# A change to a kernel

A Trainium2 kernel in Tile. Each change is traced through the code before it is run; then its result is given, and at the end why.

## The inputs

From the reference program:

~~~python
D_MODEL = 1024
BATCH = 1
SEQ = 512
DEPTH = 2
GRID_W = 64
CTX_LEN = 256
EPS = 1e-6
FOURIER_HEADS = 4
FOURIER_HEAD_DIM = D_MODEL // 8
FOURIER_WIDTH = FOURIER_HEADS * FOURIER_HEAD_DIM
HEAD_DIM = 64
N_Q_HEADS = (D_MODEL // 2) // HEAD_DIM
N_KV_HEADS = 2
GQA_GROUP = N_Q_HEADS // N_KV_HEADS
ATTN_WIDTH = N_Q_HEADS * HEAD_DIM
KV_WIDTH = N_KV_HEADS * HEAD_DIM
Q_END = FOURIER_WIDTH + ATTN_WIDTH
IN_WIDTH = Q_END + 2 * KV_WIDTH
MIX_WIDTH = FOURIER_WIDTH + ATTN_WIDTH
WINDOW = 128
BLOCK = 128
ROPE_THETA = 10000.0
POOL_WINDOWS = (2, 4, 8, 16)
POOL_GROUP = D_MODEL // len(POOL_WINDOWS)
FFN_HIDDEN = ((-(-8 * D_MODEL // 3)) + 255) // 256 * 256
N_EVEN = (DEPTH + 1) // 2
N_ODD = DEPTH // 2
kernel_name = "hybrid_fourier_window_pool_dit"
_drawn_inputs = setup_inputs
def setup_inputs(seed: int = 0) -> dict:
    key = jax.random.key(seed)
    ks = jax.random.split(key, 18)
    f32 = jnp.float32
    def nrm(k, shape, s=1.0):
        return s * jax.random.normal(k, shape, f32)
    return {
        'x': nrm(ks[0], (BATCH, SEQ, D_MODEL)),
        'c': nrm(ks[1], (BATCH, D_MODEL)),
        'ctx': nrm(ks[2], (BATCH, CTX_LEN, D_MODEL)),
        'c_ctx': nrm(ks[3], (D_MODEL,)),
        'ada_w': nrm(ks[4], (DEPTH, D_MODEL, 6 * D_MODEL), 0.5 * D_MODEL ** -0.5),
        'ada_b': nrm(ks[5], (DEPTH, 6 * D_MODEL), 0.02),
        'norm_mix_g': 1.0 + nrm(ks[6], (DEPTH, D_MODEL), 0.05),
        'norm_ffn_g': 1.0 + nrm(ks[7], (DEPTH, D_MODEL), 0.05),
        'mix_in_w': nrm(ks[8], (N_EVEN, D_MODEL, IN_WIDTH), D_MODEL ** -0.5),
        'mix_out_w': nrm(ks[9], (N_EVEN, MIX_WIDTH, D_MODEL), MIX_WIDTH ** -0.5),
        'attn_sink': nrm(ks[10], (N_EVEN, N_Q_HEADS), 0.5),
        'pool_w': nrm(ks[11], (N_ODD, len(POOL_WINDOWS), POOL_GROUP, POOL_GROUP), POOL_GROUP ** -0.5),
        'pool_scale': 1.0 + nrm(ks[12], (N_ODD, D_MODEL), 0.1),
        'ffn_w1': nrm(ks[13], (DEPTH, D_MODEL, FFN_HIDDEN), D_MODEL ** -0.5),
        'ffn_w3': nrm(ks[14], (DEPTH, D_MODEL, FFN_HIDDEN), D_MODEL ** -0.5),
        'ffn_w2': nrm(ks[15], (DEPTH, FFN_HIDDEN, D_MODEL), FFN_HIDDEN ** -0.5),
        'final_g': 1.0 + nrm(ks[16], (D_MODEL,), 0.05),
    }
def setup_inputs(seed=0):
    import zlib
    import numpy as np
    out = dict(_drawn_inputs(seed))
    spreads = {}
    factors = {'ctx': 3.798, 'norm_mix_g': 3.625, 'norm_ffn_g': 2.669, 'attn_sink': 8.0}
    for name, (base, spread) in spreads.items():
        noise = np.random.default_rng([zlib.crc32(name.encode()), seed]).standard_normal(out[name].shape)
        drawn = base * np.exp(spread * noise) if base else spread * noise
        out[name] = __import__('jax').numpy.asarray(drawn.astype(out[name].dtype))
    for name, factor in factors.items():
        out[name] = (out[name] * factor).astype(out[name].dtype)
    return out
~~~

## The kernel

This version passes the check below.

~~~python
from contextlib import ExitStack
import concourse.bass as bass
import concourse.tile as tile
from concourse import mybir
from concourse.masks import make_identity
from concourse._compat import with_exitstack
F32 = mybir.dt.float32
F32R = mybir.dt.float32r
BF16 = mybir.dt.bfloat16
AF = mybir.ActivationFunctionType
ALU = mybir.AluOpType
AX = mybir.AxisListType
PSUM = bass.MemoryType.PSUM
P = 128
T = 512
L = 256
KT = 8
D = 1024
NHID = 22
GROUPS = [(0, 8), (8, 8), (16, 6)]
EPS = 1e-6
WINS = (2, 4, 8, 16)
NEG = -1e38
TC_ARGS = {}
@with_exitstack
def kernel_body(
    ctx: ExitStack,
    tc: tile.TileContext,
    xT: bass.AP,
    cond: bass.AP,
    condR: bass.AP,
    ctxT: bass.AP,
    adaP: bass.AP,
    adaR: bass.AP,
    adaB: bass.AP,
    gains: bass.AP,
    sink: bass.AP,
    wa: bass.AP,
    wf: bass.AP,
    wo: bass.AP,
    wp: bass.AP,
    w1: bass.AP,
    w3: bass.AP,
    w2a: bass.AP,
    w2b: bass.AP,
    rope: bass.AP,
    dft: bass.AP,
    band: bass.AP,
    outT: bass.AP,
):
    nc = tc.nc
    cp = ctx.enter_context(tc.tile_pool(name="cp", bufs=1))
    wp_ = ctx.enter_context(tc.tile_pool(name="wp", bufs=3))
    mm = ctx.enter_context(tc.tile_pool(name="mm", bufs=3, space=PSUM))
    fl = ctx.enter_context(tc.tile_pool(name="fl", bufs=1, space=PSUM))
    ss = ctx.enter_context(tc.tile_pool(name="ss", bufs=2, space=PSUM))
    def act(out, in_, func=AF.Copy, **kw):
        return nc.scalar.activation(out=out, in_=in_, func=func, **kw)
    def f32(ap):
        return ap.bitcast(F32)
    cond_sb = cp.tile([P, KT, 2], F32, name="cond_sb")
    nc.sync.dma_start(out=cond_sb, in_=cond)
    h = cp.tile([P, KT, T], F32, name="h")
    for i in range(4):
        nc.sync.dma_start(out=h[:, 2 * i:2 * i + 2, :], in_=xT[:, 2 * i:2 * i + 2, :])
    adaB_sb = cp.tile([P, 2, 48], F32, name="adaB_sb")
    nc.sync.dma_start(out=adaB_sb, in_=adaB)
    g_sb = cp.tile([P, 6, KT], F32, name="g_sb")
    nc.sync.dma_start(out=g_sb, in_=gains)
    sink_sb = cp.tile([P, 8], F32, name="sink_sb")
    nc.sync.dma_start(out=sink_sb, in_=sink)
    ones = cp.tile([P, P], F32, name="ones")
    nc.vector.memset(ones, 1.0)
    eps = cp.tile([P, 1], F32, name="eps")
    nc.vector.memset(eps, EPS)
    ident = cp.tile([P, P], F32, name="ident")
    make_identity(nc, ident)
    identb = cp.tile([P, P], BF16, name="identb")
    nc.vector.tensor_copy(identb, ident)
    mask_f = wp_.tile([P, 2, P], F32, tag="whi", bufs=3, name="mask_f")
    nc.vector.memset(mask_f, 0.0)
    nc.gpsimd.affine_select(out=mask_f[:, 0, :], in_=mask_f[:, 0, :], pattern=[[1, P]],
                            compare_op=ALU.is_ge, fill=NEG, base=0, channel_multiplier=-1)
    nc.gpsimd.affine_select(out=mask_f[:, 1, :], in_=mask_f[:, 1, :], pattern=[[-1, P]],
                            compare_op=ALU.is_ge, fill=NEG, base=0, channel_multiplier=1)
    mask = cp.tile([P, 2, P], BF16, name="mask")
    nc.vector.tensor_copy(mask, mask_f)
    nsink = cp.tile([P, 8], F32, name="nsink")
    nc.vector.tensor_scalar_mul(nsink, sink_sb, -1.0)
    condB = cp.tile([P, D], F32, name="condB")
    nc.sync.dma_start(out=condB, in_=condR)
    act(condB, condB, AF.Silu)
    def raw_tile(n, name):
        return wp_.tile([P, n], F32, tag="raw", bufs=4, name=name)
    alt = {"pool": None, "n": 0}
    def load_split(src, n, name):
        raw = raw_tile(n, name + "_r")
        nc.sync.dma_start(out=raw, in_=src)
        pool, t = wp_, ""
        if alt["pool"] is not None:
            alt["n"] += 1
            if alt["n"] % 2 == 0:
                pool, t = alt["pool"], "2"
        hi = pool.tile([P, n], F32R, tag="whi" + t, bufs=3, name=name + "_h")
        act(hi, raw)
        lo = pool.tile([P, n], F32R, tag="wlo" + t, bufs=3, name=name + "_l")
        nc.vector.tensor_tensor(lo, raw, f32(hi), op=ALU.subtract)
        return hi, lo
    def passes(acc, w, m, start, stop):
        (wh, wl), (mh, ml) = w, m
        nc.tensor.matmul(acc, wh, mh, start=start, stop=False)
        nc.tensor.matmul(acc, wl, mh, start=False, stop=False)
        nc.tensor.matmul(acc, wh, ml, start=False, stop=stop)
    def ada_load(src, alloc):
        units = []
        for u in range(4):
            units.append(alloc())
            nc.sync.dma_start(out=units[-1], in_=src[:, 2 * u:2 * u + 2, :].rearrange("p k c -> p (k c)"))
        return units
    def ada_cols(rows, ps, ps2, nt, ncond):
        act(rows, ps)
        for t in range(nt):
            nc.tensor.transpose(ps2[:, t * P:(t + 1) * P], rows[:, t * P:(t + 1) * P], ident)
        red = cp.tile([P, nt, ncond], F32, tag=f"adared{nt}", bufs=2, name="red")
        v = ps2.rearrange("p (t g c) -> p t c g", t=nt, g=4, c=32)[:, :, 0:ncond, :]
        nc.vector.tensor_reduce(out=red, in_=v, op=ALU.add, axis=AX.X)
        return red
    ada = [cp.tile([P, 48], F32, name=f"ada{l}") for l in range(2)]
    def ada_cols_v(l, t0, n=8):
        for t in range(t0, t0 + n):
            r = raw_tile(1024, "ada_r")
            nc.sync.dma_start(out=r, in_=adaR[48 * l + t])
            nc.vector.scalar_tensor_tensor(out=r, in0=r, scalar=1.0, in1=condB, op0=ALU.mult, op1=ALU.mult,
                                           accum_out=ada[l][:, t:t + 1])
            if t == t0 + n - 1:
                nc.vector.tensor_tensor(ada[l][:, t0:t0 + n], ada[l][:, t0:t0 + n], adaB_sb[:, l, t0:t0 + n],
                                        op=ALU.add)
            yield
    def norm_rstd(pool, src, n, evac=False, banks=None, warm_at=1,
                  sq=("tmp", 8, "tmp", 8)):
        acc = None
        for kt in range(KT):
            s = pool.tile([P, n], F32, tag=sq[0], bufs=sq[1], name="sq") if kt else \
                pool.tile([P, n], F32, tag=sq[2], bufs=sq[3], name="sqa")
            if warm_at == KT - 1 and kt in (1, 4):
                nc.gpsimd.tensor_tensor(s, src[kt], src[kt], op=ALU.mult)
            else:
                act(s, src[kt], AF.Square)
            if kt == warm_at:
                warm = cp.tile([P, 1], F32, tag="warm", bufs=2, name="warm")
                act(warm, s[:, 0:1], AF.Sqrt)
            if acc is None:
                acc = s
            elif kt < KT - 1:
                nc.vector.tensor_tensor(acc, acc, s, op=ALU.add)
        nb = n // P
        R = 32 * nb
        ps = banks[0] if banks else mm.tile([P, 512], F32, tag="mm", name="nrm_ps")
        for m, src_ in enumerate((acc, s)):
            for b in range(nb):
                nc.tensor.matmul(ps[32 * b:32 * b + 32, 0:P], ones[:, 0:32], src_[:, b * P:(b + 1) * P],
                                 start=(m == 0), stop=(m == 1), tile_position=(0, 32 * b))
        std = cp.tile([P, P], F32, tag="std", bufs=2, name="std")
        act(std[:R], ps[:R, 0:P], AF.Sqrt, scale=1.0 / D, bias=eps[:R])
        rs = cp.tile([P, P], F32, tag="std", bufs=2, name="rs")
        nc.vector.reciprocal(out=rs[:R], in_=std[:R])
        bc = banks[1] if banks else mm.tile([P, 512], F32, tag="mm", name="bc_ps")
        for b in range(nb):
            nc.tensor.matmul(bc[:, b * P:(b + 1) * P], ident[:R, 32 * b:32 * b + 1].broadcast_to([R, P]), rs[:R],
                             start=True, stop=True)
        if not evac:
            return bc[:, :n]
        rstd = pool.tile([P, n], F32, tag="Uh" if n == T else "Ul", bufs=1, name="rstd")
        act(rstd, bc[:, :n])
        return rstd
    def norm_apply(pool, src, n, rstd, A, B, hi, lo):
        u = pool.tile([P, n], F32, tag="tmp", bufs=8, name="nrm_u")
        nc.vector.scalar_tensor_tensor(out=u, in0=src, scalar=A, in1=rstd, op0=ALU.mult, op1=ALU.mult)
        act(hi, u, AF.Identity, bias=B)
        nc.vector.scalar_tensor_tensor(out=lo, in0=u, scalar=B, in1=f32(hi), op0=ALU.add, op1=ALU.subtract)
    def scale_cols(l, t0, gi, name):
        a = cp.tile([P, KT], F32, name=name)
        nc.vector.scalar_tensor_tensor(out=a, in0=ada[l][:, t0:t0 + KT], scalar=1.0, in1=g_sb[:, gi, :],
                                       op0=ALU.add, op1=ALU.mult)
        return a
    with ExitStack() as es:
        pa = es.enter_context(tc.tile_pool(name="pa", bufs=1))
        pt = es.enter_context(tc.tile_pool(name="pt", bufs=2))
        def sl(name, n=512, dt=F32, tag="tmp", bufs=8):
            return pt.tile([P, n], dt, tag=tag, bufs=bufs, name=name)
        condS = sl("condS", n=256, tag="gr", bufs=1).rearrange("p (k c) -> p k c", k=KT)
        nc.vector.memset(condS, 0.0)
        act(condS[:, :, 0:2], cond_sb, AF.Silu)
        hv = [h[:, k, :] for k in range(KT)]
        rstd_x = norm_rstd(pt, hv, T, evac=True, warm_at=KT - 1)
        xn = []
        s1 = ss.tile([P, 1024], F32, tag="s", name="s_kv")
        s2 = ss.tile([P, 1024], F32, tag="s", name="s_cx")
        ctx_sb = [sl("ctx_sb", tag="ft", bufs=4) for _ in range(4)]
        ctx_v = [ctx_sb[k // 2][:, (k % 2) * L:(k % 2 + 1) * L] for k in range(KT)]
        XH = [sl("XH", n=4 * T, dt=F32R, tag="b8", bufs=4).rearrange("p (k t) -> p k t", k=4) for _ in range(2)]
        XL = [sl("XL", n=4 * T, dt=F32R, tag="b8", bufs=4).rearrange("p (k t) -> p k t", k=4) for _ in range(2)]
        perm_sb = pa.tile([P, P], F32, name="perm_sb")
        Ct = sl("Ct", tag="f", bufs=4)
        St = sl("St", tag="f", bufs=4)
        misc = s2[:, 512:1024]
        mcols, nu = [], [0]
        def unit():
            nu[0] += 1
            return raw_tile(512, "ada_q") if nu[0] % 3 == 0 else sl("ada_q", tag="q", bufs=8)
        adau = []
        def ada_rows(units, ps, n):
            for u, r in enumerate(units):
                for k in range(2):
                    kt = 2 * u + k
                    g = kt % 4
                    nc.tensor.matmul(ps[32 * g:32 * g + 32, :], condS[:, kt, :], r[:, k * n:(k + 1) * n],
                                     start=(kt < 4), stop=(kt >= 4), tile_position=(0, 32 * g))
        def modulation(kt):
            ps, ps2 = misc[:, 0:256], misc[:, 256:512]
            ada_rows(adau[kt], ps, 256)
            red = ada_cols(sl("rows", n=256), ps, ps2, 2, 2)
            m = cp.tile([P, 2, 2], F32, name=f"mcol{kt}")
            b = adaB_sb[:, 0, kt:kt + 9:8]
            nc.vector.tensor_tensor(m, red, b.unsqueeze(2).broadcast_to([P, 2, 2]), op=ALU.add)
            a = cp.tile([P, 2], F32, name=f"acol{kt}")
            nc.vector.tensor_scalar(a, m[:, 1, :], 1.0, g_sb[:, 0, kt:kt + 1], op0=ALU.add, op1=ALU.mult)
            mcols.append((a, m))
        wkv = []
        war = []
        def load_kt(kt):
            raw = sl("wa_r", n=774, tag="d3", bufs=8)[:, 0:768]
            adau.append(ada_load(adaP[kt], unit))
            nc.sync.dma_start(out=raw, in_=wa[kt])
            war.append(raw)
        def project_x(kt):
            raw = war[kt]
            a, m = mcols[kt]
            xh, xl = XH[kt // 4][:, kt % 4, :], XL[kt // 4][:, kt % 4, :]
            norm_apply(pt, h[:, kt, :], T, rstd_x, a[:, 0:1], m[:, 0, 0:1], xh, xl)
            xn.append((xh, xl))
            wh = wp_.tile([P, 512], F32R, tag="whi", bufs=3, name="wa_h")
            act(wh, raw[:, 0:512])
            wl = wp_.tile([P, 512], F32R, tag="wlo", bufs=3, name="wa_l")
            nc.vector.tensor_tensor(wl, raw[:, 0:512], f32(wh), op=ALU.subtract)
            if kt % 2 == 0:
                wkv.append([sl("wkv", n=640, dt=F32R, tag="p", bufs=10) for _ in range(2)])
            kh, kl = [t[:, (kt % 2) * 256:(kt % 2) * 256 + 256] for t in wkv[-1]]
            act(kh, raw[:, 512:768])
            nc.vector.tensor_tensor(kl, raw[:, 512:768], f32(kh), op=ALU.subtract)
            accs = [s1[:, 0:512], s1[:, 512:1024]] + qps
            for j in range(6):
                if j < 2:
                    w = (kh[:, j * P:(j + 1) * P], kl[:, j * P:(j + 1) * P])
                else:
                    w = (wh[:, (j - 2) * P:(j - 1) * P], wl[:, (j - 2) * P:(j - 1) * P])
                passes(accs[j], w, (xh, xl), kt == 0, kt == KT - 1)
        def project_ctx(kt):
            a, m = mcols[kt]
            ch, cl = sl("cnh", n=L, dt=F32R, tag="g", bufs=2), sl("cnl", n=L, dt=F32R, tag="f", bufs=4)
            norm_apply(pt, ctx_v[kt], L, rstd_c, a[:, 1:2], m[:, 0, 1:2], ch, cl)
            for j in range(2):
                c0 = (kt % 2) * 256 + j * P
                w = [t[:, c0:c0 + P] for t in wkv[kt // 2]]
                passes(s2[:, j * L:(j + 1) * L], w, (ch, cl), kt == 0 and j == 0, kt == KT - 1 and j == 1)
        for kt in range(3):
            load_kt(kt)
        modulation(0)
        qps = [mm.tile([P, 512], F32, tag="mm", name=f"q_ps{j}") for j in range(3)]
        qps.append(fl.tile([P, 512], F32, tag="fl", name="q_ps3"))
        modulation(1)
        for kt in range(KT):
            if kt + 3 < KT:
                load_kt(kt + 3)
            if kt + 2 < KT:
                modulation(kt + 2)
            project_x(kt)
            if kt == 3:
                for i in range(4):
                    nc.sync.dma_start(out=ctx_sb[i], in_=ctxT[:, 2 * i:2 * i + 2, :].rearrange("p k t -> p (k t)"))
                nc.sync.dma_start(out=perm_sb, in_=rope[:, 0:P])
                nc.sync.dma_start(out=Ct, in_=rope[:, P:P + 512])
                nc.sync.dma_start(out=St, in_=rope[:, P + 512:P + 1024])
            if kt == 5:
                rstd_c = norm_rstd(pt, ctx_v, L, evac=True, banks=(misc[:, 0:128], misc[:, 256:512]),
                                   sq=("g", 2, "f", 4))
            if kt == 6:
                for k in range(5):
                    project_ctx(k)
        for k in range(5, KT):
            project_ctx(k)
        r0s = []
        for src_ in [s1[:, 0:512]] + qps:
            r0 = sl("r_0", n=640, tag="p", bufs=10)
            act(r0[:, 0:512], src_)
            r0s.append(r0[:, 0:512])
        vt = [sl("vt"), sl("vt", n=L)]
        act(vt[0], s1[:, 512:1024])
        KH = [sl(f"KH{i}", n=774, dt=F32R, tag="d3", bufs=8) for i in range(2)]
        KL = [sl(f"KL{i}", n=774, dt=F32R, tag="d3", bufs=8) for i in range(2)]
        QS = [sl(f"QS{i}", dt=F32R, tag="q", bufs=8) for i in range(8)]
        VS = pa.tile([P, 6, 2, 64], F32, name="VS")
        def rot(r0, sw):
            nc.tensor.matmul(sw, perm_sb, r0, start=True, stop=True)
            t1 = sl("r_t1")
            nc.vector.tensor_tensor(t1, r0, Ct, op=ALU.mult)
            t2 = sl("r_t2")
            nc.vector.tensor_tensor(t2, sw, St, op=ALU.mult)
            r = sl("r_r")
            nc.vector.tensor_tensor(r, t1, t2, op=ALU.add)
            return r
        def split_k(src, c0, n):
            for kv in range(2):
                a, b = slice(64 * kv, 64 * kv + 64), slice(64 - 64 * kv, 128 - 64 * kv)
                act(KH[kv][a, c0:c0 + n], src[a, :])
                act(KH[kv][b, c0:c0 + n], src[a, :])
                nc.vector.tensor_tensor(KL[kv][a, c0:c0 + n], src[a, :], f32(KH[kv][a, c0:c0 + n]), op=ALU.subtract)
                act(KL[kv][b, c0:c0 + n], f32(KL[kv][a, c0:c0 + n]))
        swk = ss.tile([P, 1024], F32, tag="s", name="swk_ps")
        kr = rot(r0s[0], swk[:, 0:512])
        split_k(kr, 0, 512)
        act(vt[1], s2[:, 256:512])
        split_k(s2[:, 0:256], 512, 256)
        for j in range(4):
            if j % 2 == 0:
                sw2 = ss.tile([P, 1024], F32, tag="s", name="sw_ps")
            qr = rot(r0s[1 + j], sw2[:, (j % 2) * 512:(j % 2 + 1) * 512])
            for kv in range(2):
                a, b = slice(64 * kv, 64 * kv + 64), slice(64 - 64 * kv, 128 - 64 * kv)
                q = QS[4 * kv + j]
                act(q[a, :], qr[a, :])
                nc.vector.tensor_tensor(q[b, :], qr[a, :], f32(q[a, :]), op=ALU.subtract)
        for c in range(2):
            n = 4 if c == 0 else 2
            vp = mm.tile([P, 512], F32, tag="mm", name="v_ps")
            for b in range(n):
                nc.tensor.transpose(vp[:, b * P:(b + 1) * P], vt[c][:, b * P:(b + 1) * P], ident)
            act(VS[:, 4 * c:4 * c + n, :, :].rearrange("p b k d -> p (b k d)"), vp[:, :n * P])
        dh, dl = [], []
        for c0, n in ((0, 772), (772, 774)):
            dr = raw_tile(n, "dft_r")
            nc.sync.dma_start(out=dr, in_=dft[:, c0:c0 + n])
            a = sl("dh", n=774, dt=F32R, tag="d3", bufs=8)
            act(a[:, :n], dr)
            b = sl("dl", n=774, dt=F32R, tag="d3", bufs=8)
            nc.vector.tensor_tensor(b[:, :n], dr, f32(a[:, :n]), op=ALU.subtract)
            dh.append(a)
            dl.append(b)
        def dcon(t, c0, n, rows=P):
            return (dh[t][:rows, c0:c0 + n], dl[t][:rows, c0:c0 + n])
        CD, SD = dcon(0, 0, P), dcon(0, P, P)
        CE = [dcon(0, 256 + 258 * i, 258) for i in range(2)]
        SO = [dcon(1, 258 * i, 258) for i in range(2)]
        RW = dcon(1, 516, 258, rows=2)
        def fourier_in(i):
            fh, fl = load_split(wf[i], 1024, "wf")
            fp = mm.tile([P, 512], F32, tag="mm", name="f_ps")
            for kt in range(KT):
                s_ = slice(kt * P, (kt + 1) * P)
                passes(fp, (fh[:, s_], fl[:, s_]), xn[kt], kt == 0, kt == KT - 1)
            f = sl("f_sb", tag="f", bufs=4)
            act(f, fp)
            return f
        def fourier_dft(i, f):
            U = sl("U", n=514, tag="ft", bufs=4)
            nc.vector.memset(U[:, 257:259], 0.0)
            nc.vector.tensor_copy(U[:, 0:257:256], f[:, 0:257:256])
            nc.vector.tensor_tensor(U[:, 1:256], f[:, 1:256], f[:, 511:256:-1], op=ALU.add)
            nc.vector.tensor_tensor(U[:, 259:514], f[:, 1:256], f[:, 511:256:-1], op=ALU.subtract)
            uh = sl("Uh", n=514, dt=F32R, tag="Uh", bufs=1)
            act(uh, U)
            ul = sl("Ul", n=514, dt=F32R, tag="Ul", bufs=1)
            nc.vector.tensor_tensor(ul, U, f32(uh), op=ALU.subtract)
            gp = fl.tile([P, 512], F32, tag="fl", name="g_ps")
            for b in range(4):
                c0 = (0, 128, 258, 386)[b]
                passes(gp[:, b * P:(b + 1) * P], (uh[:, c0:c0 + P], ul[:, c0:c0 + P]), CD if b < 2 else SD, True, True)
            gh = sl("gh", dt=F32R, tag="g", bufs=2)
            gl = sl("gl", dt=F32R, tag="g", bufs=2)
            act(gh, gp)
            nc.vector.tensor_tensor(gl, gp, f32(gh), op=ALU.subtract)
            yield
            gq = fl.tile([P, 512], F32, tag="fl", name="gr_ps")
            passes(gq[0:2, 0:P], (uh[:, 256:258], ul[:, 256:258]), CD, True, True)
            rr = sl("rr", n=256, dt=F32R, tag="gr", bufs=1)
            rh, rl = rr[:, 0:P], rr[:, P:256]
            act(rh[0:2], gq[0:2, 0:P])
            nc.vector.tensor_tensor(rl[0:2], gq[0:2, 0:P], f32(rh[0:2]), op=ALU.subtract)
            yield
            ep = fl.tile([P, 512], F32, tag="fl", name="e_ps")
            for b in range(2):
                c = slice(b * P, (b + 1) * P)
                passes(ep[:, 0:258], (gh[:, c], gl[:, c]), CE[b], b == 0, False)
            passes(ep[:, 0:258], (rh[0:2], rl[0:2]), RW, False, True)
            e = sl("e_sb", n=258, tag="ft", bufs=4)
            act(e, ep[:, 0:258])
            yield
            op = fl.tile([P, 512], F32, tag="fl", name="o_ps")
            for b in range(2):
                c = slice((2 + b) * P, (3 + b) * P)
                passes(op[:, 0:258], (gh[:, c], gl[:, c]), SO[b], b == 0, b == 1)
            y = sl("y_sb", tag="ft", bufs=4)
            nc.vector.tensor_tensor(y[:, 0:256], e[:, 0:256], op[:, 0:256], op=ALU.subtract)
            nc.vector.tensor_tensor(y[:, 511:255:-1], e[:, 1:257], op[:, 1:257], op=ALU.add)
            act(YH[:, i, :], y)
            nc.gpsimd.tensor_tensor(YL[:, i, :], y, f32(YH[:, i, :]), op=ALU.subtract)
            yield
        us = [fourier_in(i) for i in range(4)]
        YH, YL, OH, OL = [sl(nm_, n=4 * T, dt=F32R, tag="b8", bufs=4).rearrange("p (k t) -> p k t", k=4)
                          for nm_ in ("YH", "YL", "OH", "OL")]
        def attn_scores(kv, i):
            blocks = [b for b in (i - 1, i, i + 1) if 0 <= b < 4]
            nb = len(blocks)
            b0 = blocks[0]
            lo_, hi_ = 512 - nb * P, 768
            nm = sl("nm", n=4, tag="nm", bufs=3)
            sm = sl("sm", n=4, tag="sm", bufs=3)
            Ps = []
            for j in range(4):
                hd = 4 * kv + j
                q = QS[hd][:, i * P:(i + 1) * P]
                sp = ss.tile([P, 1024], F32, tag="s", name="s_ps")
                for c, (k0, n) in ((lo_, (b0 * P, nb * P)), (512, (512, 256))):
                    nc.tensor.matmul(sp[:, c:c + n], q, KH[kv][:, k0:k0 + n], start=True, stop=False)
                    nc.tensor.matmul(sp[:, c:c + n], q, KL[kv][:, k0:k0 + n], start=False, stop=(c == 512))
                masks = [(b, 0 if b < i else 1) for b in blocks if b != i]
                for mi, (b, which) in enumerate(masks):
                    c = lo_ + (b - b0) * P
                    nc.tensor.matmul(sp[:, c:c + P], identb, mask[:, which, :], start=False,
                                     stop=(mi == len(masks) - 1))
                mx = sl("mx", n=1, tag="mx", bufs=4)
                nc.vector.tensor_reduce(out=mx, in_=sp[:, lo_:hi_], op=ALU.max, axis=AX.X)
                nc.vector.tensor_scalar(nm[:, j:j + 1], mx, -0.125, nsink[:, hd:hd + 1], op0=ALU.mult, op1=ALU.min)
                p = sl("p", n=640, tag="p", bufs=10)
                act(p[:, :hi_ - lo_], sp[:, lo_:hi_], AF.Exp, scale=0.125, bias=nm[:, j:j + 1],
                    accum_out=sm[:, j:j + 1])
                Ps.append(p)
                step()
            d4 = sl("d4", n=4, tag="d4", bufs=2)
            nc.vector.tensor_tensor(d4, nm, sink_sb[:, 4 * kv:4 * kv + 4], op=ALU.add)
            e4 = sl("e4", n=4, tag="e4", bufs=2)
            act(e4, d4, AF.Exp)
            s4 = sl("s4", n=4, tag="s4", bufs=2)
            nc.vector.tensor_tensor(s4, sm, e4, op=ALU.add)
            r4 = sl("r4", n=4, tag="r4", bufs=2)
            nc.vector.reciprocal(out=r4, in_=s4)
            for j in range(4):
                pj = Ps[j][:, :hi_ - lo_]
                if j > 1:
                    nc.vector.tensor_scalar_mul(pj, pj, r4[:, j:j + 1])
                else:
                    act(pj, pj, scale=r4[:, j:j + 1])
            return Ps, blocks
        def attn_out(i, Ps, blocks):
            kbs = blocks + [4, 5]
            ops = mm.tile([P, 512], F32, tag="mm", name="pv_ps")
            for n, kb in enumerate(kbs):
                ths = []
                for kv in range(2):
                    tp = mm.tile([P, 512], F32, tag="mm", name="t_ps")
                    for j in range(4):
                        nc.tensor.transpose(tp[:, j * P:(j + 1) * P], Ps[kv][j][:, n * P:(n + 1) * P], ident)
                    th = sl("th")
                    act(th, tp)
                    ths.append(th)
                for kv in range(2):
                    a = slice(64 * kv, 64 * kv + 64)
                    nc.tensor.matmul(ops[a, :], VS[:, kb, kv, :], ths[kv], start=(n == 0), stop=(n == len(kbs) - 1),
                                     tile_position=(0, 64 * kv))
                step()
            ov = ops.rearrange("p (j t) -> p j t", j=4)
            oh = OH[:, :, i * P:(i + 1) * P]
            act(oh, ov)
            nc.vector.tensor_tensor(OL[:, :, i * P:(i + 1) * P], ov, f32(oh), op=ALU.subtract)
        def mix_part(dt, half, mh, ml):
            wh, wl = load_split(wo[dt][:, half * 512:half * 512 + 512], 512, "wo")
            acc = (fl if half == 0 else mm).tile([P, 512], F32, tag="fl" if half == 0 else "mm", name="mo_ps")
            for k in range(4):
                s_ = slice(k * P, (k + 1) * P)
                passes(acc, (wh[:, s_], wl[:, s_]), (mh[:, k, :], ml[:, k, :]), k == 0, k == 3)
                if k == 3:
                    nc.vector.scalar_tensor_tensor(out=h[:, dt, :], in0=acc, scalar=ada[0][:, 16 + dt:17 + dt],
                                                   in1=h[:, dt, :], op0=ALU.mult, op1=ALU.add)
                yield
        def filler():
            for n in range(4):
                yield from fourier_dft(n, us[n])
            for dt in range(KT):
                yield from mix_part(dt, 0, YH, YL)
        def ada_filler():
            for t0 in (16, 24, 32):
                yield from ada_cols_v(0, t0)
        fill, fill2, nstep = filler(), ada_filler(), [0]
        def step():
            next(fill, None)
            nstep[0] += 1
            if nstep[0] % 2 == 0:
                next(fill2, None)
        pend = None
        for i in range(4):
            p0, blocks = attn_scores(0, i)
            if pend is not None:
                attn_out(*pend)
            p1, _ = attn_scores(1, i)
            pend = (i, (p0, p1), blocks)
        attn_out(*pend)
        for _ in fill:
            pass
        for _ in fill2:
            pass
        for dt in range(KT):
            for _ in mix_part(dt, 1, OH, OL):
                pass
    pf = ctx.enter_context(tc.tile_pool(name="pf", bufs=2))
    alt["pool"] = pf
    def sf(name, n=512, dt=F32, tag="tmp", bufs=8):
        return pf.tile([P, n], dt, tag=tag, bufs=bufs, name=name)
    def ada_filler1():
        for l, t0 in ((0, 40), (1, 0), (1, 8), (1, 16), (1, 24), (1, 32), (1, 40)):
            yield from ada_cols_v(l, t0)
    fill3 = ada_filler1()
    def ffn(l):
        A = scale_cols(l, 32, 2 + l, f"Af{l}")
        rstd = norm_rstd(pf, [h[:, k, :] for k in range(KT)], T)
        hn = []
        for kt in range(KT):
            hh, hl = sf("hnh", dt=F32R, tag="hn", bufs=16), sf("hnl", dt=F32R, tag="hn", bufs=16)
            norm_apply(pf, h[:, kt, :], T, rstd, A[:, kt:kt + 1], ada[l][:, 24 + kt:25 + kt], hh, hl)
            hn.append((hh, hl))
        for gi, (j0, nj) in enumerate(GROUPS):
            a = []
            for j in range(j0, j0 + nj):
                wA = load_split(w1[l, j], 1024, "w1")
                wB = load_split(w3[l, j], 1024, "w3")
                hp = ss.tile([P, 1024], F32, tag="s", name="h_ps")
                for kt in range(KT):
                    s_ = slice(kt * P, (kt + 1) * P)
                    for m, w in enumerate((wA, wB)):
                        passes(hp[:, m * 512:(m + 1) * 512], (w[0][:, s_], w[1][:, s_]), hn[kt], kt == 0, kt == KT - 1)
                si = sf("si")
                act(si, hp[:, 0:512], AF.Silu)
                av = sf("av")
                nc.vector.tensor_tensor(av, si, hp[:, 512:1024], op=ALU.mult)
                ah, al = sf("ah", dt=F32R, tag="a", bufs=20), sf("al", dt=F32R, tag="a", bufs=20)
                act(ah, av)
                nc.vector.tensor_tensor(al, av, f32(ah), op=ALU.subtract)
                a.append((ah, al))
                if l == 0:
                    for _ in range(3):
                        next(fill3, None)
            for dt in range(KT):
                src = w2a[l, gi, dt] if gi < 2 else w2b[l, dt]
                wh, wl = load_split(src, nj * P, "w2")
                acc = mm.tile([P, 512], F32, tag="mm", name="w2_ps")
                for j in range(nj):
                    s_ = slice(j * P, (j + 1) * P)
                    passes(acc, (wh[:, s_], wl[:, s_]), a[j], j == 0, j == nj - 1)
                nc.vector.scalar_tensor_tensor(out=h[:, dt, :], in0=acc, scalar=ada[l][:, 40 + dt:41 + dt],
                                               in1=h[:, dt, :], op0=ALU.mult, op1=ALU.add)
    ffn(0)
    bh = pf.tile([P, 1664], F32R, tag="bh", bufs=1, name="bh")
    bl = pf.tile([P, 1664], F32R, tag="bl", bufs=1, name="bl")
    for c in range(2):
        cs = slice(832 * c, 832 * c + 832)
        br = raw_tile(832, "band_r")
        nc.sync.dma_start(out=br, in_=band[:, cs])
        act(bh[:, cs], br)
        nc.vector.tensor_tensor(bl[:, cs], br, f32(bh[:, cs]), op=ALU.subtract)
    A1 = scale_cols(1, 8, 1, "Am1")
    G1 = cp.tile([P, KT], F32, name="G1")
    nc.vector.tensor_tensor(G1, ada[1][:, 16:24], g_sb[:, 5, :], op=ALU.mult)
    rstd = norm_rstd(pf, [h[:, k, :] for k in range(KT)], T)
    zerob = pf.tile([P, T], BF16, tag="zerob", bufs=1, name="zerob")
    nc.vector.memset(zerob, 0.0)
    for g in range(4):
        if g % 2 == 0:
            wph, wpl = load_split(wp[g // 2], 1024, "wp")
        xs = []
        for t in range(2):
            kt = 2 * g + t
            xh, xl = sf("pxh", dt=F32R, tag="hn", bufs=16), sf("pxl", dt=F32R, tag="hn", bufs=16)
            norm_apply(pf, h[:, kt, :], T, rstd, A1[:, kt:kt + 1], ada[1][:, kt:kt + 1], xh, xl)
            xs.append((xh, xl))
        zp = ss.tile([P, 1024], F32, tag="s", name="z_ps")
        zs = []
        for half in range(2):
            for b in range(2 * half, 2 * half + 2):
                acc = zp[:, b * 256:(b + 1) * 256]
                for k in range(2):
                    c0 = (g % 2) * 512 + k * 256
                    w = (wph[:, c0:c0 + 256], wpl[:, c0:c0 + 256])
                    x_ = (xs[k][0][:, b * P:(b + 1) * P], xs[k][1][:, b * P:(b + 1) * P])
                    passes(acc, x_, w, k == 0, k == 1)
            zh, zl = sf("zh", dt=F32R, tag="a", bufs=20), sf("zl", dt=F32R, tag="a", bufs=20)
            act(zh, zp[:, half * 512:half * 512 + 512])
            nc.vector.tensor_tensor(zl, zp[:, half * 512:half * 512 + 512], f32(zh), op=ALU.subtract)
            zs.append((zh, zl))
        for t in range(2):
            dt = 2 * g + t
            acc = mm.tile([P, 512], F32, tag="mm", name="pl_ps")
            nc.tensor.matmul(acc, identb, zerob, start=True, stop=False)
            for b in range(4):
                zh, zl = zs[b // 2]
                c0 = (b % 2) * 256 + t * P
                t0, t1, o0 = ((0, 136, 0), (120, 264, 136), (248, 392, 136), (376, 512, 280))[b]
                o0 += 416 * g
                bm = (bh[:, o0:o0 + t1 - t0], bl[:, o0:o0 + t1 - t0])
                passes(acc[:, t0:t1], (zh[:, c0:c0 + P], zl[:, c0:c0 + P]), bm, False, b == 3)
            nc.vector.scalar_tensor_tensor(out=h[:, dt, :], in0=acc, scalar=G1[:, dt:dt + 1],
                                           in1=h[:, dt, :], op0=ALU.mult, op1=ALU.add)
    ffn(1)
    rstd = norm_rstd(pf, [h[:, k, :] for k in range(KT)], T)
    for kt in range(KT):
        o = sf("fo", tag="fo", bufs=4)
        nc.vector.scalar_tensor_tensor(out=o, in0=h[:, kt, :], scalar=g_sb[:, 4, kt:kt + 1], in1=rstd,
                                       op0=ALU.mult, op1=ALU.mult)
        nc.sync.dma_start(out=outT[kt], in_=o)
def _host_layout(i):
    import numpy as np
    f = np.float32
    c_ = np.ascontiguousarray
    def kt_major(a):
        return c_(a.reshape(-1, P, a.shape[-1]).transpose(1, 0, 2))
    def unit(a):
        k, m = a.shape
        return c_(a.reshape(k // P, P, m // P, P).transpose(2, 1, 0, 3)).reshape(m // P, P, k)
    def cols(a):
        return c_(a.reshape(-1, P).T)
    o = {}
    o["xT"] = kt_major(i["x"][0].T)
    o["cond"] = c_(np.stack([cols(i["c"][0]), cols(i["c_ctx"])], axis=-1))
    o["condR"] = c_(np.broadcast_to(i["c"][0][None, :], (P, D)))
    o["ctxT"] = kt_major(i["ctx"][0].T)
    aw = i["ada_w"]
    a0 = aw[0].reshape(KT, P, 6144).transpose(1, 0, 2)
    o["adaP"] = c_(np.stack([np.concatenate(
        [a0[:, :, P * q:P * q + P], a0[:, :, 1024 + P * q:1024 + P * q + P]], axis=2) for q in range(KT)]))
    o["adaR"] = c_(aw.transpose(0, 2, 1)).reshape(96, P, D)
    o["adaB"] = c_(i["ada_b"].reshape(2, 48, P).transpose(2, 0, 1))
    o["gains"] = c_(np.stack([cols(i["norm_mix_g"][0]), cols(i["norm_mix_g"][1]), cols(i["norm_ffn_g"][0]),
                              cols(i["norm_ffn_g"][1]), cols(i["final_g"]), cols(i["pool_scale"][0])], axis=1))
    o["sink"] = c_(np.broadcast_to(i["attn_sink"][0][None, :], (P, 8)))
    w = i["mix_in_w"][0]
    qc = []
    for j in range(4):
        qc += [w[:, 512 + 64 * j:576 + 64 * j], w[:, 768 + 64 * j:832 + 64 * j]]
    o["wa"] = c_(np.concatenate(qc + [w[:, 1024:1152], w[:, 1152:1280]], axis=1)).reshape(KT, P, 768)
    o["wf"] = unit(w[:, 0:512])
    m = i["mix_out_w"][0]
    rows = [m[0:512]]
    for j in range(4):
        rows += [m[512 + 64 * j:576 + 64 * j], m[768 + 64 * j:832 + 64 * j]]
    o["wo"] = unit(np.concatenate(rows, axis=0))
    pw = i["pool_w"][0].reshape(2, 2, 2, P, 256)
    o["wp"] = c_(pw.transpose(0, 3, 1, 2, 4)).reshape(2, P, 1024)
    o["w1"] = c_(np.stack([unit(i["ffn_w1"][l]) for l in range(2)]))
    o["w3"] = c_(np.stack([unit(i["ffn_w3"][l]) for l in range(2)]))
    w2 = i["ffn_w2"]
    o["w2a"] = c_(np.stack([np.stack([unit(w2[l][1024 * g:1024 * g + 1024]) for g in range(2)]) for l in range(2)]))
    o["w2b"] = c_(np.stack([unit(w2[l][2048:]) for l in range(2)]))
    t = np.arange(T)
    inv = (f(10000.0) ** (-np.arange(16, dtype=f) / f(16))).astype(f)
    ang = np.concatenate([(t // 64).astype(f)[:, None] * inv[None], (t % 64).astype(f)[:, None] * inv[None]], axis=1)
    cosv, sinv = np.cos(ang).astype(f), np.sin(ang).astype(f)
    d = np.arange(P) % 64
    sign = np.where(d % 2 == 0, f(-1), f(1))
    perm = np.zeros((P, P), f)
    perm[np.arange(P), np.arange(P) ^ 1] = 1
    o["rope"] = c_(np.concatenate([perm, cosv[:, d // 2].T, sinv[:, d // 2].T * sign[:, None]], axis=1).astype(f))
    dd = np.outer(np.arange(P), np.arange(P)) % P
    cd, sd = np.cos(2 * np.pi * dd / P), np.sin(2 * np.pi * dd / P)
    nk = np.outer(np.arange(257), np.arange(258)) % T
    ce, so = np.cos(2 * np.pi * nk / T) / 256, np.sin(2 * np.pi * nk / T) / 256
    rw = np.zeros((P, 258))
    rw[0] = ce[256]
    o["dft"] = c_(np.concatenate([cd, sd, ce[0:P], ce[P:256], so[0:P], so[P:256], rw], axis=1).astype(f))
    bands = []
    for w_ in WINS:
        lo, hi = np.clip(t - w_ // 2, 0, T), np.clip(t + w_ // 2, 0, T)
        inside = (t[:, None] >= lo[None, :]) & (t[:, None] < hi[None, :])
        m_ = np.where(inside, 1.0 / (hi - lo)[None, :], 0.0) - np.eye(T)
        bands += [m_[0:128, 0:136], m_[128:256, 120:264], m_[384:512, 376:512]]
    o["band"] = c_(np.concatenate(bands, axis=1).astype(f))
    return o
def kernel(**inputs):
    import numpy as _np
    import concourse.bacc as _bacc
    import concourse.tile as _tile
    from concourse import mybir as _mybir
    from concourse.bass_utils import run_bass_kernel_spmd as _run
    host = _host_layout({k: _np.asarray(v) for k, v in inputs.items()})
    nc = _bacc.Bacc("TRN2", target_bir_lowering=False, num_devices=1)
    arrays, args = {}, []
    for name, a in host.items():
        arrays[f"in_{name}_dram"] = a
        args.append(nc.dram_tensor(f"in_{name}_dram", a.shape, _mybir.dt.from_np(a.dtype), kind="ExternalInput").ap())
    args.append(nc.dram_tensor("out_0_dram", (KT, P, T), _mybir.dt.from_np(_np.dtype("float32")),
                               kind="ExternalOutput").ap())
    with _tile.TileContext(nc, **TC_ARGS) as tc:
        kernel_body(tc, *args)
    r = _run(nc, [arrays], core_ids=[0])
    got = r.results[0]["out_0_dram"]
    return _np.ascontiguousarray(got.reshape(D, T).T).reshape(1, T, D)
~~~

## The check

Each version is built for the chip and then run in the instruction-level simulator with its race detector on. The run must end, and the outputs must be finite and agree with the reference within bounds. A version can fail by a data race, a semaphore race, a deadlock, NaN or inf, wrong values, a read of memory that it has not written, or a refusal by the build. The simulator fills memory that was never written with NaN and refuses most reads of bytes that still belong to an earlier tile. Tile gives a tile its slot at its first write; tiles of one tag take their slots in the order in which the code first writes them, while other ready work may be reordered; a deadlock over slots is found when the kernel is built. The race detector takes semaphore waits and drains, with what follows from them, as order. Queue order serves between TensorE's matmuls and transposes, except in the row-tile case below; on another engine it does not order a compute instruction's write after an earlier compute instruction's read, whatever the distance. It also counts as data races, when nothing orders them, two engines on one PSUM bank and 32-partition quadrant, reads included; two matmuls from different row tiles of one tiling mode into one bank and quadrant; and two Pool instructions in which different Q7 cores both read or both write the same 16 partitions, the cores being counted from each operand's start partition. A wait on an engine's compute instruction covers its earlier compute instructions. Most reads of SBUF or PSUM bytes last written under another tensor's name are refused, padding included.

## Change 1, to the kernel above

~~~diff
--- before.py
+++ after.py
@@ -492,7 +492,7 @@
                 yield from ada_cols_v(0, t0)
         fill, fill2, nstep = filler(), ada_filler(), [0]
         def step():
-            next(fill, None)
+            return
             nstep[0] += 1
             if nstep[0] % 2 == 0:
                 next(fill2, None)
~~~

### Trace

1. The diff has one hunk. In `step()`, `next(fill, None)` becomes `return`, so the `nstep` increment and `next(fill2, None)` become unreachable. It touches no shape or index. It moves all work of `filler()` (PSUM tag `fl`; SBUF tags `ft`, `Uh`, `Ul`, `g`, `gr`, `raw`, `whi`, `wlo`; tiles `YH`, `YL`) and of `ada_filler()` (tag `raw`, tile `ada[0]`) to a later place in program order.

2. Does a generator still work when nothing advances it during attention? `fill, fill2, nstep = filler(), ada_filler(), [0]` only creates the objects. The bare `return` leaves `step()` a plain function, so `attn_scores` and `attn_out` run on. The drain loops `for _ in fill: pass` and then `for _ in fill2: pass` emit the bodies, so no work is dropped, only moved.

3. The number of calls before the change: `attn_scores` runs 8 times with 4 steps each, giving 32. `attn_out` has 4, 5, 5 and 4 key blocks for i = 0..3, giving 18. The total is 50. `filler()` yields 4*4 + 8*4 = 48 times, and `ada_filler()` yields 24 times against 25 advances. Both therefore finished inside attention.

4. Slots of `b8` (4 buffers): `XH` and `XL` hold all four until the last `passes(fp, ..., xn[kt], ...)` in `fourier_in(3)`. That line is traced before attention. Now `OH` and `OL` are first written in `attn_out(0)`, and `YH` and `YL` in the drain. Four new tiles take four freed slots, so the new order forms no cycle.

5. Slots of `f` (4 buffers): the four `f_sb` tiles now live through all of attention. Does attention ask for tag `f`? Its tiles use `nm`, `sm`, `mx`, `p`, `d4`, `e4`, `s4`, `r4`, `th` (tag `tmp`) and the PSUM tags `s` and `mm`. None is `f`, `ft`, `g` or `gr`. In the drain, `fourier_dft` runs one i at a time with `U`, `e_sb`, `y_sb` in 4 slots of `ft`, whose earlier holders `ctx_sb` have been read by then. No slot wait is circular.

6. PSUM tag `fl` (1 buffer): `g_ps`, `gr_ps`, `e_ps`, `o_ps` and then `mo_ps` follow each other, each evacuated before the next. The order inside the generator is unchanged.

7. The consumer inside `filler()`: after the 16 Fourier yields comes `mix_part(dt, 0, YH, YL)`. At k == 3 it traces `scalar_tensor_tensor(out=h[:, dt, :], in0=acc, scalar=ada[0][:, 16 + dt:17 + dt], ...)`. For dt = 0 this reads column 16 of `ada[0]`, and for dt = 7 column 23. Who writes these columns?

8. Writers of `ada[0]`: `ada_cols_v(0, t0)` through `accum_out=ada[l][:, t:t + 1]`, followed at t = t0+7 by the `adaB_sb` addition. It is called for l = 0 with t0 = 16, 24, 32 in `ada_filler()`, and with t0 = 40 in `ada_filler1()`. The early `modulation(kt)` writes `mcol` and `acol` tiles, not `ada[0]`. There is no memset of it.

9. Order before the change: the first k == 3 of `mix_part` was reached on the 20th advance of `fill`. By then 9 advances of `fill2` had been made. The 8th, at step 16, had emitted column 23 and the bias addition over 16..23. The read had its producer.

10. Order now: `for _ in fill` runs to the end before `fill2` is advanced once. All eight reads of columns 16 to 23 are traced before any write of `ada[0]` exists. Tile tracks dependencies in traced order, so the later write can only become a write after a read. No semaphore wait can make the read wait for a value produced after it.

11. Could older bytes stand there? `ada0` has its own name in the `cp` pool, and its slot comes with its first write, which lies after the read. The read finds a tile that nothing has written: NaN fill, or a refusal when the access is met. It is not a finite wrong value from an ordered source.

12. The remaining places: `mix_part(dt, 1, OH, OL)` comes after the `fill2` drain and reads written columns. `ffn(0)` reads columns 24..39 after that drain, and `fill3` is untouched.

13. Weighing: the slot orders of steps 4 to 6 close, and no race appears. The certain fault is the read of `ada[0][:, 16:24]` before its first write, on every schedule. If it were let through, NaN would enter `h`, but the unwritten read is met first. The forecast is a failure by reading never-written memory.

Verdict before the run: it reads memory that it has not written, or goes out of bounds (chance of passing: 2 in 100).

### Result

The version read memory that it had not written, or went out of bounds.

~~~text
RuntimeError: Attempt to read data for sbuf tensor ada0_109 (id: 19) accessed memory that's uninitialized
~~~

## Trying a fix

Steps 10 and 13 found it. The message's `ada0_109` (id: 19) matches the tile named `ada0`, that is `ada[0]`; its columns 16 to 23 are read while `fill` drains. The repair must put `fill2`, their only writer, before `fill`, leaving `step()` empty as the change wants.

~~~diff
--- before.py
+++ after.py
@@ -505,7 +505,7 @@
             pend = (i, (p0, p1), blocks)
         attn_out(*pend)
+        for _ in fill2:
+            pass
         for _ in fill:
-            pass
-        for _ in fill2:
             pass
         for dt in range(KT):
~~~

All 24 yields of `fill2` now write columns 16 to 39 before the first `mix_part` reads column 16. Its `ada_r` tiles pass through the 4 `raw` slots one after another, each freed by its own multiply, and need nothing from `fill`. The orders of `b8`, `ft`, `f` and `fl` stay as traced in steps 4 to 6. The remaining risk is a slot or race fault that the unwritten read hid; none is visible. Chance of passing: 95 in 100.

The patched version passed the check.

The run confirms that the gate columns have their producer once `fill2` drains first; the patched version was not run on a chip. The swap cures the fault and keeps `step()` empty. It gives up having the Fourier units traced ahead of the 24 `ada_filler()` units, of which only the first 8 must precede `mix_part`. Another place to mend would be eight advances of `fill2` just before the `fill` loop.

## Why change 1 failed

The rule is the check's own: most reads, this one included, need an earlier write of those bytes, and Tile draws its dependencies from the traced order, so a write traced later cannot supply the read. Before the change, one advance of `fill2` for every two of `fill` protected these lines. A chip would be harmed too (not run): by the traced order the gate values are computed after `h` was updated with whatever SBUF held.

The trace in hindsight. The trace's forecast was right, and by the true cause. Steps 7, 8 and 10 decided it, and they hold. Recounted: 32 + 18 = 50 steps, 48 and 24 yields, first gate read on advance 20 of `fill` with 9 advances of `fill2` behind it. The message settles the choice that step 11 left open: a refused read, not NaN carried onward. The slot findings of steps 4 to 6 agree with the build having reached the simulator, and the patched version, which keeps those orders, passed.

To carry over. When a change stops or reorders interleaved generators that are later drained one after another, list what each one reads and check that the write it needs has been emitted before the read; a producer in a generator drained later is enough only if that generator has already been advanced past the write. In the earlier kernel only the alternating advances put the writes of columns 16 to 23 of `ada[0]` first.
